# A change to a kernel

A Trainium2 kernel in Tile. Each change is traced through the code before it is run; then its result is given, and at the end why.

## The inputs

From the reference program:

~~~python
D_MODEL = 1024
BATCH = 1
SEQ = 512
DEPTH = 2
DEC_BATCH = 8
DEC_SEQ = 16
PAST_LEN = 512
CHUNK = 64
D_MIX = D_MODEL
D_LRU = D_MIX // 4
LRU_HEADS = 4
LRU_BLOCK = D_LRU // LRU_HEADS
CONV_W = 4
LRU_C = 8.0
D_SSM = D_MIX // 4
SSM_GROUP = 16
SSM_GROUPS = D_SSM // SSM_GROUP
SSM_STATE = 64
HEAD_DIM = 64
N_Q_HEADS = (D_MIX // 2) // HEAD_DIM
N_KV_HEADS = 2
GQA_GROUP = N_Q_HEADS // N_KV_HEADS
D_ATT = N_Q_HEADS * HEAD_DIM
D_KV = N_KV_HEADS * HEAD_DIM
WINDOW = 128
BAND_PREV = WINDOW // CHUNK
ROPE_THETA = 10000.0
D_IN = 2 * D_LRU + D_SSM + D_ATT + 2 * D_KV
D_FF = 4 * D_MODEL
RMS_EPS = 1e-6
NEG_INF = -1e30
kernel_name = "hybrid_rglru_s5_swa_stream_step"
F32 = jnp.float32
~~~

The reference program's inputs, by name, type and shape:

~~~text
x_prompt: float32 [1, 512, 1024]
x_sample: float32 [8, 16, 1024]
cache_conv_a: float32 [2, 8, 3, 256]
state_lru: float32 [2, 8, 256]
state_ssm_re: float32 [2, 8, 16, 64]
state_ssm_im: float32 [2, 8, 16, 64]
cache_k: float32 [2, 8, 128, 2, 64]
cache_v: float32 [2, 8, 128, 2, 64]
norm1: float32 [2, 1024]
w_in: float32 [2, 1024, 1536]
conv_w: float32 [2, 4, 256]
conv_b: float32 [2, 256]
w_rg: float32 [2, 4, 64, 64]
b_rg: float32 [2, 256]
w_ig: float32 [2, 4, 64, 64]
b_ig: float32 [2, 256]
lru_lambda: float32 [2, 256]
ssm_a_re: float32 [2, 16, 64]
ssm_a_im: float32 [2, 16, 64]
ssm_b_re: float32 [2, 16, 64, 16]
ssm_b_im: float32 [2, 16, 64, 16]
ssm_c_re: float32 [2, 16, 16, 64]
ssm_c_im: float32 [2, 16, 16, 64]
ssm_d: float32 [2, 256]
ssm_log_dt: float32 [2, 16]
w_glu: float32 [2, 256, 256]
b_glu: float32 [2, 256]
attn_sinks: float32 [2, 8]
w_out: float32 [2, 1024, 1024]
norm2: float32 [2, 1024]
w_up: float32 [2, 1024, 4096]
w_down: float32 [2, 4096, 1024]
norm_f: float32 [1024]
~~~

## The kernel

This version passes the check below. Parts that the changes do not touch are left out, as marked.

~~~python
import math
from contextlib import ExitStack
import numpy as np
import concourse.bass as bass
import concourse.tile as tile
from concourse import mybir
from concourse._compat import with_exitstack
from concourse.masks import make_identity
F32 = mybir.dt.float32
F32R = mybir.dt.float32r
I32 = mybir.dt.int32
AF = mybir.ActivationFunctionType
OP = mybir.AluOpType
AX = mybir.AxisListType
DM = 1024
NG = 320
DEPTH = 2
PAST = 512
_INS = [
    "x_prompt", "x_sample", "cache_conv_a", "state_lru", "state_ssm_re", "state_ssm_im", "cache_k", "cache_v",
    "norm1", "w_in", "conv_w", "conv_b", "w_rg", "b_rg", "w_ig", "b_ig", "lru_lambda",
    "ssm_a_re", "ssm_a_im", "ssm_b_re", "ssm_b_im", "ssm_c_re", "ssm_c_im", "ssm_d", "ssm_log_dt",
    "w_glu", "b_glu", "attn_sinks", "w_out", "norm2", "w_up", "w_down", "norm_f",
]
_OUTS = [
    ("yT", (2, 128, 8, 320)), ("coll", (2, 128, 2, 36)), ("send", (2, 128, 144)),
    ("kp", (2, 128, 128)), ("vp", (2, 128, 128)), ("ks", (2, 2, 128, 64)), ("vs", (2, 2, 128, 64)),
]
def _rope_tables():
# ... lines 30 to 32 left out
    for g in range(2):
        pos[g, :256] = 256 * g + np.arange(256)
        pos[g, 256:] = PAST + np.tile(np.arange(16), 4)
# ... lines 36 to 41 left out
def _cols(a):
    a = np.asarray(a)
    return a.reshape(-1, 128).T
_SM = ["norm1", "norm2", "conv_w", "conv_b", "b_rg", "b_ig", "lru_lambda", "ssm_d", "b_glu", "norm_f"]
def _layout(inputs):
    I = {n: np.asarray(inputs[n]) for n in _INS}
    A = {}
# ... lines 49 to 51 left out
    def tiles(w):
        return w.reshape(8, 128, -1, 128).transpose(2, 1, 0, 3)
# ... lines 54 to 56 left out
    orow = np.concatenate([np.arange(512), 512 + qcol - 768])
    A["w_in"] = np.stack([tiles(I["w_in"][l][:, ccol]) for l in range(DEPTH)])
    A["w_out"] = np.stack([tiles(I["w_out"][l][orow]) for l in range(DEPTH)])
    A["w_up"] = np.stack([tiles(I["w_up"][l]) for l in range(DEPTH)])
    A["w_down"] = np.stack([np.stack([tiles(I["w_down"][l][1024 * c:1024 * c + 1024]) for c in range(4)]) for l in range(DEPTH)])
    sm = [_cols(I[n]) for n in _SM]
    dup = lambda v: np.concatenate([v, v], 0)
    sm.append(dup(I["ssm_a_re"].reshape(32, 64).T))
    sm.append(dup(I["ssm_a_im"].reshape(32, 64).T))
    sm.append(np.broadcast_to(I["ssm_log_dt"].reshape(1, 32), (128, 32)))
    cc = np.concatenate([I["cache_conv_a"].reshape(48, 256), I["state_lru"].reshape(16, 256)], 0)
    sm.append(cc.reshape(64, 2, 128).transpose(2, 1, 0).reshape(128, 128))
    sk = I["attn_sinks"].reshape(2, 4, 2)
    sm.append(np.repeat(sk.transpose(2, 0, 1).reshape(2, 8), 64, 0))
    sm.append(np.repeat(I["attn_sinks"].T, 16, 0))
    st = np.concatenate([I["state_ssm_re"], I["state_ssm_im"]], -1)
    sm.append(st.transpose(3, 0, 1, 2).reshape(128, 256))
    A["sm"] = np.concatenate(sm, 1)
    br, bi = (I[n].transpose(0, 2, 1, 3).reshape(2, 64, 256) for n in ("ssm_b_re", "ssm_b_im"))
    cr, ci = (I[n].transpose(0, 3, 1, 2).reshape(2, 64, 256) for n in ("ssm_c_re", "ssm_c_im"))
    st = lambda u, v: np.concatenate([u, v], 1)
    A["bc"] = np.stack([st(br, bi), st(bi, br), st(cr, ci), st(ci, cr)], 2)
    gate = np.zeros((DEPTH, 128, 2, 2, 128), np.float32)
# ... lines 80 to 89 left out
def _returned(R):
# ... lines 91 to 95 left out
    conv_s, conv_p = coll[:, 9:33].reshape(2, 8, 3, 256), coll[:, 33:36].reshape(2, 1, 3, 256)
    send = R["send"].transpose(0, 2, 1)
    ss, sp = send[:, 0:128].reshape(2, 8, 16, 128), send[:, 128:144].reshape(2, 1, 16, 128)
    k_p = R["kp"].transpose(0, 2, 1).reshape(2, 1, 128, 2, 64)
    v_p = R["vp"].reshape(2, 1, 128, 2, 64)
# ... lines 101 to 105 left out
    def __init__(self, t):
        self.t = t
    def at(self, off, *shape, parts=128):
        n = 1
        for s in shape:
            n *= s
        v = self.t[0:parts, off:off + n]
        if len(shape) == 2:
            v = v.rearrange("p (a b) -> p a b", b=shape[1])
        elif len(shape) == 3:
            v = v.rearrange("p (a b c) -> p a b c", b=shape[1], c=shape[2])
        elif len(shape) == 4:
            v = v.rearrange("p (a b c d) -> p a b c d", b=shape[1], c=shape[2], d=shape[3])
        return v
@with_exitstack
def encoder_kernel(ctx: ExitStack, tc: tile.TileContext, a, o):
    nc = tc.nc
    PE, V, S, G = nc.tensor, nc.vector, nc.scalar, nc.gpsimd
    mm = PE.matmul
    tt = V.tensor_tensor
    act = S.activation
    def gcopy(out, in_):
        return G.tensor_scalar(out, in_, 1.0, 0.0, OP.mult, OP.add)
    def pool(name, bufs, **kw):
        return ctx.enter_context(tc.tile_pool(name=name, bufs=bufs, **kw))
# ... lines 131 to 136 left out
    def bank(tag):
        return pm.tile([128, 512], F32, tag=tag, name=tag, bufs=banks[tag])
    def bank3(tag, b, c):
        return bank(tag)[:, 0:b * c].rearrange("p (b c) -> p b c", c=c)
    def transpose(out, in_):
        n = in_.shape[0]
        PE.transpose(out, in_, ident[0:n, 0:n])
    def bigr():
        return big.tile([128, 8, 2, NG], F32R, tag="big", name="bigr")
    def bigf():
        return big.tile([128, 5192], F32, tag="big", name="bigf")
    ident = cst.tile([128, 128], F32, name="ident")
    make_identity(nc, ident)
    ones = cst.tile([128, 1], F32, name="ones")
    G.memset(ones, 1.0 / DM)
    act(cst.tile([128, 1], F32, name="early"), ones, AF.Exp)
    sgn = cst.tile([128, 1], F32, name="sgn")
    G.memset(sgn[0:64], -1.0)
    G.memset(sgn[64:128], 1.0)
    msg = cst.tile([128, 1], F32, name="msg")
    G.memset(msg[0:64], 1.0)
    G.memset(msg[64:128], -1.0)
    xT = cst.tile([128, 2, 8, NG], F32, name="xT")
    sm = cst.tile([128, a["sm"].shape[1]], F32, name="sm")
# ... lines 161 to 171 left out
    nskp = cst.tile([128, 2, 4], F32, name="nskp")
    nsks = cst.tile([128, 2], F32, name="nsks")
    hcols = cst.tile([128, 12], F32, name="hcols")
    l2sp = cst.tile([128, 2, 4], F32, name="l2sp")
    Mm = cst.tile([128, 8, 4, 16], F32, name="Mm")
    G.memset(Mm, 0.0)
    tab = cst.tile([128, 3840], F32, name="tab")
    setup = [bigf(), 0]
    def stile(parts, *shape):
        n = 1
        for v in shape:
            n *= v
        v = Carve(setup[0]).at(setup[1], *shape, parts=parts)
        setup[1] += n
        return v
    def dma(out, in_):
        return nc.sync.dma_start(out, in_)
    def wload(src, n):
        raw = wp.tile([128, 4, 128], F32, tag="raw", name="raw", bufs=4)
        dma(raw, src[:, 4 * n:4 * n + 4])
        return raw
    def wunit(src, raws=None):
        out = []
        for n in range(2):
            raw = raws[n] if raws else wload(src, n)
            h = wp.tile([128, 4, 128], F32R, tag="wh", name="wh")
            l = wp.tile([128, 4, 128], F32R, tag="wl", name="wl", bufs=4)
            act(h, raw, AF.Copy)
            tt(l, raw, h.bitcast(F32), OP.subtract)
            out.append((h, l))
        return out
    def wfull(src, raws=None):
        if raws:
            return raws
        l = wp.tile([128, 4, 128], F32R, tag="wl", name="wl", bufs=4).bitcast(F32)
        h = wload(src, 0)
        dma(l, src[:, 4:8])
        return h, l
    class Unit:
        def __init__(self, src, prods, norm=None, full=False, raws=None):
            self.src, self.prods, self.norm, self.full, self.raws = src, prods, norm, full, raws
            self.w = self.mid = None
        def load(self):
            if self.w is None:
                self.w = wfull(self.src, self.raws) if self.full else wunit(self.src, self.raws)
        def half(self, pt, m, n):
            for k in range(4 * n, 4 * n + 4):
                if self.full:
                    mm(pt, lhsT=self.w[n][:, k % 4], rhs=m[:, k], start=k == 0, stop=k == 7)
                else:
                    h, l = self.w[n]
                    mm(pt, lhsT=h[:, k % 4], rhs=m[:, k, 0], start=k == 0, stop=False)
                    mm(pt, lhsT=h[:, k % 4], rhs=m[:, k, 1], start=False, stop=False)
                    mm(pt, lhsT=l[:, k % 4], rhs=m[:, k, 0], start=False, stop=k == 7)
    def stream(items):
        items = list(items)
        units = [i for i in items if isinstance(i, Unit)]
        wait, late = [], []
        def clear(all_=False):
            for f in late:
                f()
            late.clear()
            while wait and (wait[0][0].norm is None or wait[0][0].norm.r is not None):
                unit, evac, pt = wait.pop(0)
                more = evac(pt)
                if more is not None:
                    late.append(more)
        for it in items:
            if not isinstance(it, Unit):
                it()
                continue
            it.load()
            n = units.index(it) + 1
            if n < len(units):
                units[n].load()
            for m, evac in it.prods:
                m = m() if callable(m) else m
                pt = bank("mm")[:, 0:NG]
                for half in range(2):
                    it.half(pt, m, half)
                    if half == 0:
                        if it.mid:
                            it.mid()
                            it.mid = None
                        clear()
                    yield
                wait.append((it, evac, pt))
            it.w = None
        clear()
        clear()
        assert not wait
    def run(*gens):
        for g in gens:
            for _ in g:
                pass
    def chain(*gens):
        for g in gens:
            yield from g
    def later(f):
        yield from f()
    def weave(steps, weights, fill, m):
        done, w, total = 0, 0, sum(weights)
        for v in weights:
            next(steps, None)
            w += v
            while done < int(w * m / total + 1e-6):
                next(fill, None)
                done += 1
    def turns(fill, m):
        for _ in range(m):
            next(fill, None)
    class Norm:
        def __init__(self, g, gain, full=False):
            self.g, self.gain, self.full = g, gain, full
            if full:
                c = Carve(bigf())
                self.h, self.sq = c.at(0, 8, NG), c.at(8 * NG, 8, NG)
            else:
                self.h = bigr() if gain is not None else None
            self.ss = tp.tile([128, NG], F32, tag="ss", name="ss", bufs=1)
            self.todo, self.r = [], None
        def scaled(self, k):
            x = xT[:, self.g, k]
            if self.full:
                V.tensor_scalar(self.h[:, k], x, self.gain(k), None, OP.mult)
            elif self.gain is not None:
                c = self.gain(k)
                act(self.h[:, k, 0], x, AF.Copy, scale=c)
                V.scalar_tensor_tensor(self.h[:, k, 1], x, c, self.h[:, k, 0].bitcast(F32), OP.mult, OP.subtract)
        def square(self, k):
            x = xT[:, self.g, k]
            if self.full and self.g == 0:
                act(self.sq[:, k], x, AF.Square)
                if k == 0:
                    V.tensor_scalar(self.sq[:, 0], self.sq[:, 0], 1e-6 * DM / 128, None, OP.add)
                self.todo.append((self.sq[:, k], k == 0, k == 7))
            elif k == 0:
                act(self.ss, x, AF.Square)
            else:
                sq = tp.tile([128, NG], F32, tag="sq", name="sq", bufs=1)
                tail = self.gain is None and k > 5
                if tail:
                    tt(sq, x, x, OP.mult)
                else:
                    act(sq, x, AF.Square)
                if k == 7 and tail:
                    self.todo.append((sq, False, True))
                elif k == 7 or tail:
                    V.scalar_tensor_tensor(self.ss, self.ss, 1e-6 * DM / 128, sq, OP.add, OP.add)
                    self.todo.append((self.ss, True, not tail))
                else:
                    G.tensor_tensor(self.ss, self.ss, sq, OP.add)
        def sums(self, v, start, stop):
            if start:
                self.bank = bank("fin")
            for i, t0 in enumerate((0, 128, 192)):
                mm(self.bank[:, 320 + i:321 + i], lhsT=v[:, t0:t0 + 128], rhs=ones, start=start and i == 0, stop=stop and i == 2)
        def flush(self):
            for t in self.todo:
                self.sums(*t)
            self.todo = []
        def add(self, k):
            self.scaled(k)
            self.square(k)
        def rsqrt(self):
            x = self.bank[:, 320:323]
            w = tp.tile([128, 2, 3], F32, tag="rsq", name="rsq", bufs=2)
            wi = tp.tile([128, 3], I32, tag="rsqi", name="rsqi", bufs=2)
# ... lines 340 to 350 left out
        def finish(self):
            with tc.high_priority():
                self.r = self.broadcast(self.rsqrt())
        def broadcast(self, y):
            b = self.bank[:, 0:NG]
            for i, (t0, p0) in enumerate(((0, 0), (128, 0), (256, 64))):
                n = 128 - p0
                mm(b[:, t0:t0 + n], lhsT=y[p0:128, i:i + 1].to_broadcast([n, 128]), rhs=ident[p0:128, p0:128], start=True, stop=True)
            r = tp.tile([128, NG], F32, tag="r", name="r", bufs=2)
            act(r, b, AF.Copy, scale=0.375)
            return r
    def small_prep():
        for n, name in enumerate(("b_rg", "b_ig", "b_glu")):
            V.tensor_scalar(hcols[:, 4 * n:4 * n + 4], cols[:, W[name]:W[name] + 4], 0.5, None, OP.mult)
        V.tensor_scalar(nskp, skp, -1.0, None, OP.mult)
        V.tensor_scalar(nsks, sks, -1.0, None, OP.mult)
# ... lines 367 to 382 left out
    def lru_const():
        lam = cols[:, W["lru_lambda"]:W["lru_lambda"] + 4]
        w = stile(128, 4, 4)
        z, z2, p, mx = (w[:, i] for i in range(4))
        both = stile(128, 2, 36)
        ab, y = both[:, 0, 0:4], both[:, 1, 0:4]
        V.tensor_scalar(mx, lam, -1.0, 0.0, OP.mult, OP.max)
        V.scalar_tensor_tensor(ab, lam, -1.0, lam, OP.mult, OP.min)
        V.tensor_copy(both[:, 0, 4:36], cT[:, 64:96])
        exp_small(both[:, 1], both[:, 0], 36)
        V.tensor_scalar(z, y, 2.0, None, OP.add)
        V.reciprocal(z, z)
        tt(z, z, y, OP.mult)
        tt(z2, z, z, OP.mult)
        V.tensor_scalar(p, z2, 1.0 / 15, 1.0 / 13, OP.mult, OP.add)
        for c in (1.0 / 11, 1.0 / 9, 1.0 / 7, 1.0 / 5, 1.0 / 3, 1.0):
            tt(p, p, z2, OP.mult)
            V.tensor_scalar(p, p, c, None, OP.add)
        tt(p, p, z, OP.mult)
        V.scalar_tensor_tensor(p, p, 2.0, mx, OP.mult, OP.add)
        V.tensor_scalar(l2sp[:, 0], p, -4.0, None, OP.mult)
        V.tensor_scalar(l2sp[:, 1], p, 2.0, None, OP.mult)
        return both[:, 1, 4:36]
    s5s = cst.tile([128, 9, 32], F32, name="s5s")
    AR, AIS, C4, S4, RHO, A4R, A4I, FR, FIS = (s5s[:, i] for i in range(9))
    def s5_small(dt):
        lr, li = cT[:, 0:32], cT[:, 32:64]
        w = stile(128, 13, 32)
        x, mag, th, k, r, ar, c1, sn, ai, den, t1, t2, nr = (w[:, i] for i in range(13))
        tt(x, lr, dt, OP.mult)
        exp_small(mag, x, 32)
        tt(th, li, dt, OP.mult)
        V.tensor_scalar(k, th, 0.15915494309189535, 12582912.0, OP.mult, OP.add)
        V.tensor_scalar(k, k, 12582912.0, None, OP.subtract)
        V.scalar_tensor_tensor(r, k, -6.28125, th, OP.mult, OP.add)
        V.scalar_tensor_tensor(r, k, -1.93500518798828125e-3, r, OP.mult, OP.add)
        V.scalar_tensor_tensor(r, k, -3.0199159819e-7, r, OP.mult, OP.add)
        V.tensor_scalar(r, r, -3.1415925, 3.1415925, OP.max, OP.min)
        act(sn, r, AF.Sin)
        act(ar, r, AF.Abs)
        V.tensor_scalar(ar, ar, -1.0, 1.57079632679, OP.mult, OP.add)
        act(c1, ar, AF.Sin)
        tt(AR, mag, c1, OP.mult)
        tt(ai, mag, sn, OP.mult)
        V.tensor_scalar(AIS, ai, sgn, None, OP.mult)
        tt(den, lr, lr, OP.mult)
        tt(t1, li, li, OP.mult)
        tt(den, den, t1, OP.add)
        V.reciprocal(den, den)
        V.tensor_scalar(nr, AR, -1.0, None, OP.add)
        tt(t1, nr, lr, OP.mult)
        tt(t2, ai, li, OP.mult)
        tt(t1, t1, t2, OP.add)
        tt(FR, t1, den, OP.mult)
        tt(t1, ai, lr, OP.mult)
        tt(t2, nr, li, OP.mult)
        tt(t1, t1, t2, OP.subtract)
        tt(t1, t1, den, OP.mult)
        V.tensor_scalar(FIS, t1, sgn, None, OP.mult)
        for _ in range(2):
            tt(t1, sn, c1, OP.mult)
            tt(t2, sn, sn, OP.mult)
            V.tensor_scalar(c1, t2, -2.0, 1.0, OP.mult, OP.add)
            V.tensor_scalar(sn, t1, 2.0, None, OP.mult)
        V.tensor_copy(C4, c1)
        V.scalar_tensor_tensor(S4, sn, -1.0, sgn.to_broadcast([128, 32]), OP.mult, OP.mult)
        tt(t1, mag, mag, OP.mult)
        tt(RHO, t1, t1, OP.mult)
        tt(A4R, RHO, C4, OP.mult)
        V.scalar_tensor_tensor(A4I, RHO, -1.0, S4, OP.mult, OP.mult)
    def cmul(eng, out, jout, wr, wis, z, jz, tmp, conj=False):
        A, B = (OP.subtract, OP.add) if conj else (OP.add, OP.subtract)
        eng.tensor_tensor(tmp, wis, jz, OP.mult)
        eng.tensor_tensor(out, wr, z, OP.mult)
        eng.tensor_tensor(out, out, tmp, A)
        if jout is not None:
            eng.tensor_tensor(tmp, wis, z, OP.mult)
            eng.tensor_tensor(jout, wr, jz, OP.mult)
            eng.tensor_tensor(jout, jout, tmp, B)
    def s5_const(L, K):
# ... lines 463 to 465 left out
        K["B"] = cst.tile([128, 8, 128], F32, name="Bm")
        K["C"] = cst.tile([128, 16, 4, 16], F32, name="Cm")
        K["M"] = Mm
        lay = lambda t: t[:, 16 * L:16 * L + 16]
        ar, ais, fr, fis = (lay(t).unsqueeze(2).to_broadcast([128, 16, 16]) for t in (AR, AIS, FR, FIS))
        pk = lambda t: t.rearrange("p (k r) c -> p k r c", r=2)
        bst, jb, r0, r1, tm = (c.at(256 * i, 16, 16) for i in range(5))
        Rp = c.at(1280, 8, 2, 4, 16)
        slot = lambda s: Rp[:, :, :, s]
        w4 = lambda t: pk(t)
        dma(c.at(0, 512), a["bc"][L, :, 0:2].rearrange("p a b -> p (a b)"))
        dma(c.at(3072, 512), a["bc"][L, :, 2:4].rearrange("p a b -> p (a b)"))
# ... lines 478 to 482 left out
        for q in range(2):
            b = bank3("sm", 4, 128)
            for i in range(4):
                transpose(b[:, i], Rp[:, 4 * q + i].rearrange("p r s c -> p (r s c)"))
            act(K["B"][:, 4 * q:4 * q + 4], b, AF.Copy)
        v0, v1, tm = (c.at(2304 + 256 * i, 16, 16) for i in range(3))
        cc, jc = (c.at(3072 + 256 * i, 16, 16) for i in range(2))
# ... lines 490 to 496 left out
        M = K["M"]
# ... lines 498 to 502 left out
        for p in (0, 64):
            act(M[p:p + 64, :, 3], b[p:p + 64, :, p // 64], AF.Copy)
            for t in range(3):
                dma(M[p:p + 16 * t + 16, :, t], M[p + 48 - 16 * t:p + 64, :, 3])
# ... lines 507 to 509 left out
        G.memset(s1[:, :, 0:1], 0.0)
        gcopy(cos[:, :, 1], lay(C4))
        gcopy(s1[:, :, 1], lay(S4))
        n = 2
        while n < 64:
# ... lines 515 to 524 left out
            t1, t2 = tmp[:, :, 0:m], tmp[:, :, 32:32 + m]
            cb, sb = cm_.to_broadcast([128, 16, m]), sm_.to_broadcast([128, 16, m])
            c0, s0 = cos[:, :, 1:n], s1[:, :, 1:n]
            c1, sd = cos[:, :, n + 1:2 * n], s1[:, :, n + 1:2 * n]
# ... lines 529 to 535 left out
        for t in (cos, s1):
            V.tensor_copy(t[:, :, 64:80].rearrange("p g (b n) -> p g b n", n=4),
                          t[:, :, 0:4].unsqueeze(2).to_broadcast([128, 16, 4, 4]))
        V.tensor_copy(rho, lay(RHO).unsqueeze(2).to_broadcast([128, 16, 80]))
        G.memset(rho[:, :, 0:1], 0.0)
        G.memset(rho[:, :, 64:80:4], 0.0)
    def layer_small(L, P):
        gg = cst.tile([128, 1024], F32, tag="gg", name="gg")
        dma(gg, a["gg"][L])
        P["bd"] = [gg[:, 256 * n:256 * n + 256].rearrange("p (t c) -> p t c", t=2) for n in range(2)]
        P["wglu"] = gg[:, 512:1024].rearrange("p (k c) -> p k c", k=2)
        P["s0"] = s0v[:, L]
        P["coll"] = cst.tile([128, 2, 36], F32, tag="coll", name="coll")
        P["send"] = cst.tile([128, 144], F32, tag="send", name="send")
        P["S5"] = {}
        yield from s5_const(L, P["S5"])
    def gelu2(eng, out, x):
        w = tp.tile([128, NG], F32, tag="gw", name="gw", bufs=1)
        act(w, x, AF.Square, scale=math.sqrt(0.044715))
        eng.scalar_tensor_tensor(w, w, 1.0, x, OP.add, OP.mult)
        act(w, w, AF.Tanh, scale=0.7978845608028654)
        V.scalar_tensor_tensor(out, w, 1.0, x, OP.add, OP.mult)
    class Proj:
        pass
    def in_alloc(q, *names):
        sh = {"uap": (2, 336), "ub": (2, NG), "q": (4, 256), "qS": (4, 4, 16), "ga": (2, NG), "kS": (64,), "vS": (64,)}
        for n in names:
            if not hasattr(q, n):
                setattr(q, n, tp.tile([128, *sh[n]], F32, tag=n, name=n, bufs=2 if n in ("ub", "q", "qS") else 1))
    def in_evac(L, P, g, q, kind, i, pt):
        r = q.r
        in_alloc(q, *{"ua": ("uap",), "k": ("kS",), "v": ("vS",), "q": ("q", "qS")}.get(kind, (kind,)))
        early = q.early[kind] if kind in q.early else 0
        if kind == "ub" and i < early:
            act(q.ub[:, i], pt, AF.Copy)
            G.tensor_tensor(q.ub[:, i], q.ub[:, i], r, OP.mult)
        elif kind == "ua" and i < early:
            u = q.uap[:, i]
            v = u[:, 259:335].rearrange("p (b t) -> p b t", t=19)[:, :, 3:19]
            act(u[:, 3:259], pt[:, 0:256], AF.Copy)
            act(v, pt[:, 256:320].rearrange("p (b t) -> p b t", t=16), AF.Copy)
            G.tensor_tensor(u[:, 3:259], u[:, 3:259], r[:, 0:256], OP.mult)
            G.tensor_tensor(v, v, r[:, 256:320].rearrange("p (b t) -> p b t", t=16), OP.mult)
        elif kind == "ua":
            u = q.uap[:, i]
            tt(u[:, 3:259], pt[:, 0:256], r[:, 0:256], OP.mult)
            tt(u[:, 259:335].rearrange("p (b t) -> p b t", t=19)[:, :, 3:19],
               pt[:, 256:320].rearrange("p (b t) -> p b t", t=16), r[:, 256:320].rearrange("p (b t) -> p b t", t=16), OP.mult)
        elif kind == "ub":
            tt(q.ub[:, i], pt, r, OP.mult)
        elif kind == "ga":
            t = tp.tile([128, NG], F32, tag="t", name="t", bufs=2)
            tt(t, pt, r, OP.mult)
            gelu2(V, q.ga[:, i], t)
        elif kind == "v":
            vT = tp.tile([128, NG], F32, tag="t", name="t", bufs=2)
            tt(vT, pt, r, OP.mult)
            gcopy(q.vS, vT[:, 256:320])
            def turn():
                b = bank3("sm", 2, 128)
                for j in range(2):
                    transpose(b[:, j], vT[:, 128 * j:128 * j + 128])
                act(kvs[L]["vt"][:, 2 * g:2 * g + 2], b, AF.Copy)
            return turn
        else:
            sw = tp.tile([128, NG], F32, tag="sw", name="sw", bufs=2)
            for p in range(0, 128, 64):
                act(sw[p:p + 32], pt[p + 32:p + 64], AF.Copy)
                act(sw[p + 32:p + 64], pt[p:p + 32], AF.Copy)
            G.tensor_tensor(sw, sw, q.sinr, OP.mult)
            if kind == "q":
                t = tp.tile([128, NG], F32, tag="t", name="t", bufs=2)
                tt(t, pt, q.cosr, OP.mult)
                tt(q.q[:, i], t[:, 0:256], sw[:, 0:256], OP.add)
                v4 = lambda z: z[:, 256:320].rearrange("p (b t) -> p b t", t=16)
                tt(q.qS[:, :, i], v4(t), v4(sw), OP.add)
            else:
                t = tp.tile([128, NG], F32, tag="t", name="t", bufs=2)
                tt(t, pt, q.cosr, OP.mult)
                tt(kvs[L]["kT"][:, 256 * g:256 * g + 256], t[:, 0:256], sw[:, 0:256], OP.add)
                tt(q.kS, t[:, 256:320], sw[:, 256:320], OP.add)
    kvs = {}
    def in_proj(L, g, norm, q, raws=None):
        w_in = a["w_in"][L]
        units = [("ua", 0), ("ua", 1), ("ub", 0), ("ub", 1), ("k", 0), ("v", 0)]
        units += [("q", i) for i in range(4)] + [("ga", 0), ("ga", 1)]
        order = (4, 5, 6, 7, 8, 9, 0, 1, 2, 3, 10, 11) if L == 0 and g == 0 else range(12)
        def begin():
            if g == 0:
                kvs[L] = {"kT": cst.tile([128, 512], F32, tag="kT", name="kT"), "vt": cst.tile([128, 4, 128], F32, tag="vt", name="vt")}
            q.early = {"ua": 2, "ub": 2} if L == 0 and g == 0 else {"ua": 2}
        def factors():
            norm.finish()
            q.r = norm.r
            cs = tp.tile([128, 2, NG], F32, tag="cs", name="cs", bufs=1)
            q.cosr, q.sinr = cs[:, 0], cs[:, 1]
            dma(cs, a["rope"][g])
            for t in (q.cosr, q.sinr):
                G.tensor_tensor(t, t, q.r, OP.mult)
        def evac(kind, i):
            def f(pt):
                with tc.high_priority():
                    return in_evac(L, None, g, q, kind, i, pt)
            return f
        items = [Unit(w_in[n], [(lambda: norm.h, evac(*units[n]))], norm, norm.full, raws if n == order[0] else None) for n in order]
        items[1].mid, items[2].mid = norm.flush, factors
        return [begin] + items
    def lru(L, P, g, q, mix, c):
        u = q.uap
        LP = 332
        us = u[:, :, 259:335].rearrange("p c (b t) -> p c b t", t=19)
        if g == 0:
            G.memset(u[:, :, 0:3], 0.0)
        else:
            gcopy(u[:, :, 0:3], P["coll"][:, :, 33:36])
        gcopy(us[:, :, :, 0:3], ccT[:, :, 24 * L + 12 * g:24 * L + 12 * g + 12].rearrange("p c (b t) -> p c b t", t=3))
        col = lambda name, n: cols[:, W[name] + n:W[name] + n + 1]
        x2, t2, i2 = (c.at(3200 + 2 * LP * n, 2, LP) for n in range(3))
        for ct in range(2):
            xc, t_, i_ = x2[:, ct], t2[:, ct], i2[:, ct]
            act(xc, u[:, ct, 0:LP], AF.Identity, scale=col("conv_w", 8 * L + ct), bias=col("conv_b", 2 * L + ct))
            for j in range(1, 4):
                V.scalar_tensor_tensor(xc, u[:, ct, j:j + LP], col("conv_w", 8 * L + 2 * j + ct), xc, OP.mult, OP.add)
            gcopy(P["coll"][:, ct, 9 + 12 * g:21 + 12 * g].rearrange("p (b t) -> p b t", t=3), us[:, ct, :, 16:19])
            gcopy(P["coll"][:, ct, 33:36], u[:, ct, 256:259])
        for ct in range(2):
            xc, t_, i_ = x2[:, ct], t2[:, ct], i2[:, ct]
            yield
            for n, dst in enumerate((t_, i_)):
                b = bank("sm")[:, 0:LP]
                mm(b, lhsT=P["bd"][n][:, ct], rhs=xc, start=True, stop=True)
                act(dst, b, AF.Tanh, scale=0.5, bias=hcols[:, 4 * n + 2 * L + ct:4 * n + 2 * L + ct + 1])
            V.scalar_tensor_tensor(i_, i_, 1.0, xc, OP.add, OP.mult)
            a_ = xc
            ns, sp = (l2sp[:, n, 2 * L + ct:2 * L + ct + 1] for n in range(2))
            act(a_, t_, AF.Exp, scale=ns, bias=ns)
            act(t_, t_, AF.Tanh, scale=sp, bias=sp)
        yield
        act(t2, t2, AF.Sqrt, scale=0.25)
        V.scalar_tensor_tensor(t2, x2, 1.0, t2, OP.add, OP.mult)
        tt(i2, i2, t2, OP.mult)
        G.memset(x2[:, :, 258:LP:19], 0.0)
        gcopy(i2[:, :, 258:LP:19], ccT[:, :, 48 + 8 * L + 4 * g:48 + 8 * L + 4 * g + 4])
        h = t2
        for ct in range(2):
            init = 0.0 if g == 0 else P["coll"][:, ct, 8:9]
            V.tensor_tensor_scan(h[:, ct], x2[:, ct], i2[:, ct], init, OP.mult, OP.add)
        gcopy(P["coll"][:, :, 8:9], h[:, :, 255:256])
        hs = h[:, :, 256:332].rearrange("p c (b t) -> p c b t", t=19)[:, :, :, 3:19]
        gcopy(P["coll"][:, :, 4 * g:4 * g + 4], hs[:, :, :, 15])
        ov = i2[:, :, 0:NG]
        G.tensor_tensor(ov[:, :, 0:256], h[:, :, 0:256], q.ga[:, :, 0:256], OP.mult)
        G.tensor_tensor(ov[:, :, 256:320].rearrange("p c (b t) -> p c b t", t=16), hs,
                        q.ga[:, :, 256:320].rearrange("p c (b t) -> p c b t", t=16), OP.mult)
        mix = mix()
        act(mix[:, 0:2, 0], ov, AF.Copy, scale=0.5)
        V.scalar_tensor_tensor(mix[:, 0:2, 1], ov, 0.5, mix[:, 0:2, 0].bitcast(F32), OP.mult, OP.subtract)
        if g == 1:
            dma(o["coll"][L], P["coll"])
    def s5(L, P, g, q, mix, c):
        K = P["S5"]
        u = q.ub
        D, J, Us, zz = c.at(0, 16, 80), c.at(1280, 16, 80), c.at(2560, 2, 4, 80), c.at(2560, 2, NG)
        f = lambda t: t.rearrange("p g n -> p (g n)")
        col = lambda name, n: cols[:, W[name] + n:W[name] + n + 1]
        bl, e, je = (tp.tile([128, 16, 5], F32, tag=n, name=n) for n in ("bl", "se", "sj"))
        cts = [(ct, slice(8 * ct, 8 * ct + 8)) for ct in range(2)]
        for ct, gs in cts:
# ... lines 704 to 707 left out
            for t in range(4):
                transpose(b[:, t], u[:, ct, t::4])
            act(u2.rearrange("p g t c -> p t g c"), b.rearrange("p t (g c) -> p t g c", c=16), AF.Copy)
        for ct, gs in cts:
            yield
# ... lines 713 to 717 left out
        for ct, gs in cts:
            yield
            d, jz = D[:, gs], J[:, gs]
            bs = [bank3("sm", 4, 80) for r in range(2)]
            for k in range(4):
                for r, p in enumerate((slice(0, 64), slice(64, 128))):
                    mm(bs[r][:, k], lhsT=K["B"][p, 4 * ct + k], rhs=Us[p, ct, k], start=True, stop=True)
            for r, b in enumerate(bs):
                ev = lambda t: t[:, r::2]
                act(ev(bl[:, gs]), b[:, :, 63:80:4], AF.Copy)
                sw = ev(jz)
                for h in range(2):
                    act(sw[64 * h:64 * h + 64], b[64 - 64 * h:128 - 64 * h], AF.Copy)
                tt(ev(d)[:, :, 1:80], b[:, :, 0:79], ev(K["cos"][:, gs])[:, :, 1:80], OP.mult)
        if g == 0:
            G.memset(D[:, :, 0:1], 0.0)
        else:
            gcopy(D[:, :, 0:1], P["send"][:, 128:144].unsqueeze(2))
        for ct, gs in cts:
            d, jz = D[:, gs], J[:, gs]
            cos, s1, rho = (K[n][:, gs] for n in ("cos", "s1", "rho"))
            G.tensor_tensor(jz[:, :, 0:79], jz[:, :, 0:79], s1[:, :, 1:80], OP.mult)
            G.tensor_tensor(d[:, :, 1:80], d[:, :, 1:80], jz[:, :, 0:79], OP.add)
            gcopy(d[:, :, 64:80:4].rearrange("p g b -> p b g"), P["s0"][:, 4 * g:4 * g + 4, gs])
            V.tensor_tensor_scan(f(d), f(rho), f(d), 0.0, OP.mult, OP.add)
            for h in range(2):
                act(jz[64 * h:64 * h + 64], d[64 - 64 * h:128 - 64 * h], AF.Copy)
            tt(d, d, cos, OP.mult)
            G.tensor_tensor(jz, jz, s1, OP.mult)
            tt(d, d, jz, OP.subtract)
        for ct, gs in cts:
            yield
            d = D[:, gs]
            y2 = c.at(1280 + 640 * ct, 4, 4, 32, parts=80)
            bs = [bank3("sm", 4, 64)[0:80] for r in range(2)]
            tc2 = lambda t: t.rearrange("p t c -> p (t c)")
            for k in range(4):
                for r, p in enumerate((slice(0, 64), slice(64, 128))):
                    mm(bs[r][:, k], lhsT=Us[p, ct, k], rhs=tc2(K["M"][p, 4 * ct + k]), start=k == 0, stop=False)
            for k in range(4):
                for r in range(2):
                    mm(bs[r][:, k], lhsT=d[:, 2 * k + r], rhs=tc2(K["C"][:, 8 * ct + 2 * k + r]), start=False, stop=k == 3)
            for r, b in enumerate(bs):
                act(y2[:, :, :, 16 * r:16 * r + 16], b.rearrange("p k (t c) -> p t k c", c=16), AF.Copy)
        for ct, gs in cts:
            y2 = c.at(1280 + 640 * ct, 4, 4, 32, parts=80)
            yield
            b = bank3("sm", 4, 80)
            for t in range(4):
                transpose(b[:, t], y2[:, t].rearrange("p k c -> p (k c)"))
            n4 = lambda t: t.rearrange("p (n t) -> p n t", t=4)
            V.scalar_tensor_tensor(n4(zz[:, ct]), n4(u[:, ct]), col("ssm_d", 2 * L + ct), b.rearrange("p t n -> p n t"), OP.mult, OP.add)
            gelu2(V, zz[:, ct], zz[:, ct])
        sl = D[:, :, 63:80:4]
        for h in range(2):
            act(je[64 * h:64 * h + 64], sl[64 - 64 * h:128 - 64 * h], AF.Copy)
        lay = lambda t: t[:, 16 * L:16 * L + 16].unsqueeze(2).to_broadcast([128, 16, 5])
        G.tensor_tensor(e, sl, lay(A4R), OP.mult)
        G.tensor_tensor(je, je, lay(A4I), OP.mult)
        G.tensor_tensor(e, e, je, OP.add)
        G.tensor_tensor(e, e, bl, OP.add)
        gcopy(P["send"][:, 128:144], e[:, :, 0])
        gcopy(P["send"][:, 64 * g:64 * g + 64].rearrange("p (b g) -> p g b", b=4), e[:, :, 1:5])
        sg = c.at(1280, 2, NG)
        yield
        for ct in range(2):
            b = bank("sm")[:, 0:NG]
            for k in range(2):
                mm(b, lhsT=P["wglu"][:, k, 128 * ct:128 * ct + 128], rhs=zz[:, k], start=k == 0, stop=k == 1)
            act(sg[:, ct], b, AF.Tanh, scale=0.25, bias=hcols[:, 8 + 2 * L + ct:9 + 2 * L + ct])
        V.scalar_tensor_tensor(sg, sg, 1.0, zz, OP.add, OP.mult)
        mix = mix()
        act(mix[:, 2:4, 0], sg, AF.Copy, scale=0.25)
        V.scalar_tensor_tensor(mix[:, 2:4, 1], sg, 0.25, mix[:, 2:4, 0].bitcast(F32), OP.mult, OP.subtract)
        if g == 1:
            dma(o["send"][L], P["send"])
    def attention(L, P, g, q, mix, c, cs, base):
        c, mix = c(), mix()
        kcT, p = c.at(0, 2, 2, 144), [c.at(640 + 288 * n, 2, 144) for n in range(2)]
        vc, pt = c.at(1280, 2, 2, 128), [c.at(640 + 288 * n, 2, 128) for n in range(2)]
        half = [slice(32 * n, 32 * n + 16) for n in range(2)]
        vn, pn = ([c.at(v, 2, 128)[h] for h in half] for v in (1792, 2048))
        sets = [[cs.at(base + 640 * n, 2, 320) for n in range(2)], [c.at(640 * n, 2, 320) for n in range(2)]]
        PTs = [c.at(1280 + 512 * n, 2, 256) for n in range(2)]
        kT, vt = kvs[L]["kT"], kvs[L]["vt"]
        def loads():
            for hf in range(2):
                dma(kcT[:, hf, :, 0:128], a["kc"][L, 2 * g + hf])
                dma(vc[:, hf], a["vc"][L, 2 * g + hf])
        def own():
            gcopy(kcT[:, :, :, 128:144], q.kS.rearrange("p (h b t) -> p h b t", t=16, h=2))
            b = bank3("sm", 4, 128)[0:16]
            for hf in range(2):
                for i in range(2):
                    transpose(b[:, 2 * hf + i], q.vS[:, 16 * (2 * hf + i):16 * (2 * hf + i) + 16])
            for hf in range(2):
                V.tensor_copy(vn[hf], b[:, 2 * hf:2 * hf + 2])
        def stores():
            dma(o["vs"][L, g], q.vS)
            dma(o["ks"][L, g], q.kS)
            if g == 1:
                dma(o["vp"][L], vt[:, 3])
                dma(o["kp"][L], kT[:, 384:512])
        def soft(b, x, sk, nsk, one):
            st4 = tp.tile([128, 5, 4], F32, tag="st4", name="st4", bufs=2)
            mx, nm, den, es, rd = (st4[:, n] for n in range(5))
            n2 = 2 * len(b)
            for m in range(len(b)):
                V.reduce_max(mx[:, 2 * m:2 * m + 2], b[m], axis=AX.X)
            if one:
                V.tensor_scalar(nm, mx, -0.125, nsk, OP.mult, OP.min)
            else:
                V.scalar_tensor_tensor(nm, mx, -0.125, nsk, OP.mult, OP.min)
            for n in range(n2):
                act(x[n // 2][:, n % 2], b[n // 2][:, n % 2], AF.Exp, scale=0.125, bias=nm[:, n:n + 1], accum_out=den[:, n:n + 1])
            if one:
                act(es, nm, AF.Exp, bias=sk)
            else:
                tt(es, sk, nm, OP.add)
                act(es, es, AF.Exp)
            tt(rd, den, es, OP.add)
            V.reciprocal(rd, rd)
            for n in range(n2):
                v = x[n // 2][:, n % 2]
                (G if n % 2 else V).tensor_scalar(v, v, rd[:, n:n + 1], None, OP.mult)
        def sprobs():
            bs = [bank3("sm", 2, 256) for hf in range(2)]
            for hf, b in enumerate(bs):
                for i in range(2):
                    for kv in range(2):
                        mm(b[64 * kv:64 * kv + 64, i, 0:144], lhsT=q.qS[64 * kv:64 * kv + 64, 2 * hf + i].rearrange("p i t -> p (i t)"),
                           rhs=kcT[64 * kv:64 * kv + 64, hf, i], start=True, stop=True)
            soft([b[:, :, 0:144] for b in bs], p, sks[:, L:L + 1], nsks[:, L:L + 1], True)
        def sturned(hf):
            b = bank3("sm", 4, 128)
            for n in range(2):
                transpose(b[:, n], p[hf][:, n, 0:128])
                transpose(b[0:16, 2 + n], p[hf][:, n, 128:144])
            act(pt[hf], b[:, 0:2], AF.Copy)
            V.tensor_copy(pn[hf], b[0:16, 2:4])
        def svalues(hf):
            b = bank3("sm", 2, 64)
            for n in range(2):
                for own_, (v, w) in enumerate(((vc[:, hf], pt[hf]), (vn[hf], pn[hf]))):
                    for kv in range(2):
                        ps = slice(64 * kv, 64 * kv + 64)
                        mm(b[ps, n], lhsT=v[:, n, ps], rhs=w[:, n, ps], start=own_ == 0, stop=own_ == 1)
            src = b.rearrange("p b (i q) -> p b i q", i=4)
            dst = mix[:, 4:8, :, 256 + 32 * hf:288 + 32 * hf].rearrange("p i h (b q) -> p b i h q", b=2)
            act(dst[:, :, :, 0], src, AF.Copy)
            tt(dst[:, :, :, 1], src, dst[:, :, :, 0].bitcast(F32), OP.subtract)
        def geo(cq):
            j, ch = 2 * g + cq // 2, cq % 2
            cc = 2 * j + ch
            nk = 64 * min(cc + 1, 3)
            return j, ((1,) if j == 0 else (0, 1)), nk, 64 * max(cc - 2, 0), 256 - nk, 64 - 64 * ch
# ... lines 874 to 888 left out
        def turned(cq, kv):
            j, kts, nk, k0, st, w0 = geo(cq)
            b = bank("sm").rearrange("p (t n q) -> p t n q", t=2, n=2)
            for kt in kts:
                for n in range(2):
                    transpose(b[:, kt, n], sets[cq % 2][kv][:, n, w0 + 128 * kt:w0 + 128 * kt + 128])
            t0 = kts[0]
            src = b[:, t0:2].rearrange("p t n q -> p t (n q)")
            if kv == 0:
                act(PTs[kv][:, t0:2], src, AF.Copy)
            else:
                V.tensor_copy(PTs[kv][:, t0:2], src)
        def values(cq):
            j, kts, nk, k0, st, w0 = geo(cq)
            b = bank("sm")[:, 0:256]
            for kv in range(2):
                for kt in kts:
                    mm(b[64 * kv:64 * kv + 64, :], lhsT=vt[:, j - 1 + kt, 64 * kv:64 * kv + 64], rhs=PTs[kv][:, kt],
                       start=kt == kts[0], stop=kt == 1)
            src = b.rearrange("p (i q) -> p i q", i=4)
            q0 = 64 * cq
            act(mix[:, 4:8, 0, q0:q0 + 64], src, AF.Copy)
            tt(mix[:, 4:8, 1, q0:q0 + 64], src, mix[:, 4:8, 0, q0:q0 + 64].bitcast(F32), OP.subtract)
        def turn(cq):
            for kv in range(2):
                turned(cq, kv)
        def urgent(f, *v):
            with tc.high_priority():
                f(*v)
        loads()
# ... lines 919 to 925 left out
        urgent(sturned, 0)
        yield
        urgent(sturned, 1)
        stores()
        yield
        urgent(svalues, 0)
        urgent(svalues, 1)
        yield
        urgent(probs, 1)
        yield
        for cq in range(4):
            urgent(turn, cq)
            yield
            if cq < 2:
                urgent(probs, cq + 2)
                yield
            urgent(values, cq)
            yield
    TURNS = {False: "A0 L3 S1 S1 L1 S1 S1 L1 S2 S6 A1 A1 L6 A2 A1 A1 A1 A1 S2 A1 A1 S2 A1 A1 S3 A1 A1 S3 A1 A1 S2 A1 A1".split(),
             True: "A1 A1 A1 A1 A1 A1 A1 A1 L4 A1 A1 L1 A1 S1 S1 L1 A1 A2 S1 S1 A1 A1 S2 S6 A1 L6 A1 A1 S2 S2 S2 S2 S2".split()}
    WEIGHTS = {k: [int(t[1:]) for t in v] for k, v in TURNS.items()}
    def mixers(L, P, g, q, out, scratch=None):
        c = Carve(bigf() if scratch is None else scratch)
        mix = []
        def gens(n):
            if not mix:
                mix.append(bigr())
            return mix[0]
        out["mix"] = gens
        ca = []
        def catt():
            if not ca:
                ca.append(Carve(tp.tile([128, 2304], F32, tag="att", name="att")))
            return ca[0]
        G3 = {"L": lru(L, P, g, q, lambda: gens(0), c), "S": s5(L, P, g, q, lambda: gens(0), c),
              "A": attention(L, P, g, q, lambda: gens(0), catt, c, 3200 if scratch is None else 1280)}
        for t in TURNS[scratch is not None]:
            next(G3[t[0]], None)
            yield
        for v in G3.values():
            assert next(v, "end") == "end"
    def out_tile(L, g, k, pt, norm):
        tt(xT[:, g, k], xT[:, g, k], pt, OP.add)
        if norm is not None:
            norm.add(k)
    def out_proj(L, g, mix, hm):
        def begin():
            hm[g] = Norm(g, lambda k: cols[:, W["norm2"] + 8 * L + k:W["norm2"] + 8 * L + k + 1])
        evac = lambda k: lambda pt: out_tile(L, g, k, pt, hm[g])
        return [begin] + [Unit(a["w_out"][L, k], [(lambda: mix["mix"](0), evac(k))]) for k in range(8)]
    mark = {}
    def up_evac(norm, am, f, pt):
        t = tp.tile([128, NG], F32, tag="t", name="t", bufs=2)
        V.scalar_tensor_tensor(t, pt, 0.0, norm.r, OP.max, OP.mult)
        act(t, t, AF.Square)
        mark["pool"] = gcopy(am[:, f, 0], t)
        mark["dve"] = tt(am[:, f, 1], t, am[:, f, 0].bitcast(F32), OP.subtract)
    def mlp(L, c, gs, hm, nxt=None, norms=None, fresh=()):
        am = {}
        def begin():
            for g in gs:
                am[g] = bigr()
        def up(g, f):
            return (lambda: hm[g].h, lambda pt: up_evac(hm[g], am[g], f, pt))
        def down(g, k):
            def evac(pt):
                if k == 0 and nxt:
                    norms[g] = nxt(g)
                out_tile(L, g, k, pt, norms[g] if nxt else None)
            return (lambda: am[g], evac)
        ups = [Unit(a["w_up"][L, 8 * c + f], [up(g, f) for g in gs], hm[gs[0]] if fresh and f < 3 else None) for f in range(8)]
        items = [begin] + ups + [Unit(a["w_down"][L, c, k], [down(g, k) for g in gs]) for k in range(8)]
        for g in fresh:
            ups[1].mid, ups[2].mid = (lambda g=g: hm[g].flush()), (lambda g=g: hm[g].finish())
        return items
    n1 = lambda L: (lambda k: cols[:, 8 * L + k:8 * L + k + 1])
    norms = {}
    def first(g):
        norms[g] = Norm(g, n1(0), full=True)
        raws = []
        for k in range(0, 8, 2):
            dma(xT[:, g, k:k + 2], a["x"][g, :, k:k + 2])
            if g == 0 and k < 4:
                raws.append(wload(a["w_in"][0, 4], k // 2))
        for k in range(8):
            norms[g].add(k)
        return raws
    def finals(g):
        for k in range(8):
            c = cols[:, W["norm_f"] + k:W["norm_f"] + k + 1]
            act(xT[:, g, k], xT[:, g, k], AF.Copy, scale=c)
        norms[g].finish()
        r = norms[g].r
        b = norms[g].bank[:, 0:NG]
        for k in range(8):
            if k % 3 == 2:
                G.tensor_tensor(xT[:, g, k], xT[:, g, k], r, OP.mult)
            else:
                V.scalar_tensor_tensor(xT[:, g, k], xT[:, g, k], 0.375, b, OP.mult, OP.mult)
            if k % 2:
                dma(o["yT"][g, :, k - 1:k + 1], xT[:, g, k - 1:k + 1])
    ctx.enter_context(tc.manual_schedule(engines={mybir.EngineType.PE}))
    warm = bank("fin")
    for _ in range(12):
        mm(warm[:, 0:128], lhsT=Mm[:, 0:2].rearrange("p a b c -> p (a b c)"), rhs=Mm[:, 0:2].rearrange("p a b c -> p (a b c)"), start=True, stop=True)
    dma(sm[:, 0:80], a["sm"][:, 0:80])
    raws = first(0)
    P = {}
    q, m = [Proj(), Proj()], [{}, {}]
    A = stream(in_proj(0, 0, norms[0], q[0], raws))
    turns(A, 2)
    dma(sm[:, 80:], a["sm"][:, 80:])
    small_prep()
    s5_small(lru_const())
    small = layer_small(0, P)
    next(small)
    first(1)
    turns(A, 10)
    M = mixers(0, P, 0, q[0], m[0], setup[0])
    tw = WEIGHTS[True]
    F = chain(A, stream(in_proj(0, 1, norms[1], q[1])))
    weave(M, tw[0:9], F, 9)
    run(small)
    weave(M, tw[9:], F, 19)
    tw = WEIGHTS[False]
    for L in range(DEPTH):
        last = L == DEPTH - 1
        if L:
            F = stream(in_proj(L, 1, norms[1], q[1]))
            turns(F, 10)
        M = mixers(L, P, 1, q[1], m[1])
        hm = {}
        F = chain(F, stream(out_proj(L, 0, m[0], hm)), later(lambda: stream(mlp(L, 0, (0,), hm, fresh=(0,)))))
        weave(M, tw, F, 58 if L else 52)
        run(M, F)
        run(stream(out_proj(L, 1, m[1], hm)))
        run(stream(mlp(L, 0, (1,), hm, fresh=(1,))))
        F = stream(mlp(L, 1, (0, 1), hm))
        turns(F, 16)
        if not last:
            P = {}
            small = layer_small(L + 1, P)
            with tc.issue_after(mark["pool"].ins), tc.issue_after(mark["dve"].ins):
                next(small)
        run(F)
        F = stream(mlp(L, 2, (0, 1), hm))
        if not last:
            weave(small, [1, 1], F, 40)
        run(F)
        nxt = (lambda g: Norm(g, None)) if last else (lambda g: Norm(g, n1(L + 1)))
        norms = {}
        F = stream(mlp(L, 3, (0,), hm, nxt, norms))
        if last:
            run(F)
            items = mlp(L, 3, (1,), hm, nxt, norms)
            items[2].mid, items[4].mid = norms[0].flush, lambda: finals(0)
            run(stream(items))
        else:
            run(F)
            q, m = [Proj(), Proj()], [{}, {}]
            F = stream(in_proj(L + 1, 0, norms[0], q[0]))
            turns(F, 10)
            M = mixers(L + 1, P, 0, q[0], m[0])
            F = chain(F, stream(mlp(L, 3, (1,), hm, nxt, norms)))
            weave(M, tw, F, 46)
            run(M, F)
    norms[1].flush()
    finals(1)
def _build(arrays):
    import concourse.bacc as bacc
    nc = bacc.Bacc("TRN2", target_bir_lowering=False, num_devices=1)
    a, o = {}, {}
    for name, v in arrays.items():
        a[name] = nc.dram_tensor(name, v.shape, mybir.dt.from_np(v.dtype), kind="ExternalInput").ap()
    for name, shape in _OUTS:
        o[name] = nc.dram_tensor(name, shape, F32, kind="ExternalOutput").ap()
    with tile.TileContext(nc, schedule_with_timeline_sim=True) as tc:
        encoder_kernel(tc, a, o)
    return nc
def kernel(**inputs):
    from concourse.bass_utils import run_bass_kernel_spmd as _run
    arrays = _layout(inputs)
    nc = _build(arrays)
    r = _run(nc, [arrays], core_ids=[0])
    return _returned(r.results[0])
~~~

## The check

Each version is built for the chip and then run in the instruction-level simulator with its race detector on. The run must end, and the outputs must be finite and agree with the reference within bounds. A version can fail by a data race, a semaphore race, a deadlock, NaN or inf, wrong values, a read of memory that it has not written, or a refusal by the build. The simulator fills memory that was never written with NaN and refuses most reads of bytes that still belong to an earlier tile. Tile gives a tile its slot at its first write; tiles of one tag take their slots in the order in which the code first writes them, while other ready work may be reordered; a deadlock over slots is found when the kernel is built.

## Change 1, to the kernel above

~~~diff
--- before.py
+++ after.py
@@ -611,15 +611,15 @@
                 tt(q.qS[:, :, i], v4(t), v4(sw), OP.add)
             else:
                 t = tp.tile([128, NG], F32, tag="t", name="t", bufs=2)
-                tt(t, pt, q.cosr, OP.mult)
+                mark["k"] = tt(t, pt, q.cosr, OP.mult)
                 tt(kvs[L]["kT"][:, 256 * g:256 * g + 256], t[:, 0:256], sw[:, 0:256], OP.add)
                 tt(q.kS, t[:, 256:320], sw[:, 256:320], OP.add)
-    kvs = {}
+    kvs, mark = {}, {}
     def in_proj(L, g, norm, q, raws=None):
         w_in = a["w_in"][L]
         units = [("ua", 0), ("ua", 1), ("ub", 0), ("ub", 1), ("k", 0), ("v", 0)]
         units += [("q", i) for i in range(4)] + [("ga", 0), ("ga", 1)]
-        order = (4, 5, 6, 7, 8, 9, 0, 1, 2, 3, 10, 11) if L == 0 and g == 0 else range(12)
+        order = (5, 0, 1, 4, 6, 7, 8, 9, 2, 3, 10, 11) if L == 0 and g == 0 else range(12)
         def begin():
             if g == 0:
                 kvs[L] = {"kT": cst.tile([128, 512], F32, tag="kT", name="kT"), "vt": cst.tile([128, 4, 128], F32, tag="vt", name="vt")}
@@ -630,8 +630,9 @@
             cs = tp.tile([128, 2, NG], F32, tag="cs", name="cs", bufs=1)
             q.cosr, q.sinr = cs[:, 0], cs[:, 1]
             dma(cs, a["rope"][g])
-            for t in (q.cosr, q.sinr):
-                G.tensor_tensor(t, t, q.r, OP.mult)
+            with tc.high_priority():
+                for t in (q.cosr, q.sinr):
+                    G.tensor_tensor(t, t, q.r, OP.mult)
         def evac(kind, i):
             def f(pt):
                 with tc.high_priority():
@@ -768,16 +769,6 @@
             n4 = lambda t: t.rearrange("p (n t) -> p n t", t=4)
             V.scalar_tensor_tensor(n4(zz[:, ct]), n4(u[:, ct]), col("ssm_d", 2 * L + ct), b.rearrange("p t n -> p n t"), OP.mult, OP.add)
             gelu2(V, zz[:, ct], zz[:, ct])
-        sl = D[:, :, 63:80:4]
-        for h in range(2):
-            act(je[64 * h:64 * h + 64], sl[64 - 64 * h:128 - 64 * h], AF.Copy)
-        lay = lambda t: t[:, 16 * L:16 * L + 16].unsqueeze(2).to_broadcast([128, 16, 5])
-        G.tensor_tensor(e, sl, lay(A4R), OP.mult)
-        G.tensor_tensor(je, je, lay(A4I), OP.mult)
-        G.tensor_tensor(e, e, je, OP.add)
-        G.tensor_tensor(e, e, bl, OP.add)
-        gcopy(P["send"][:, 128:144], e[:, :, 0])
-        gcopy(P["send"][:, 64 * g:64 * g + 64].rearrange("p (b g) -> p g b", b=4), e[:, :, 1:5])
         sg = c.at(1280, 2, NG)
         yield
         for ct in range(2):
@@ -789,6 +780,16 @@
         mix = mix()
         act(mix[:, 2:4, 0], sg, AF.Copy, scale=0.25)
         V.scalar_tensor_tensor(mix[:, 2:4, 1], sg, 0.25, mix[:, 2:4, 0].bitcast(F32), OP.mult, OP.subtract)
+        sl = D[:, :, 63:80:4]
+        for h in range(2):
+            act(je[64 * h:64 * h + 64], sl[64 - 64 * h:128 - 64 * h], AF.Copy)
+        lay = lambda t: t[:, 16 * L:16 * L + 16].unsqueeze(2).to_broadcast([128, 16, 5])
+        G.tensor_tensor(e, sl, lay(A4R), OP.mult)
+        G.tensor_tensor(je, je, lay(A4I), OP.mult)
+        G.tensor_tensor(e, e, je, OP.add)
+        G.tensor_tensor(e, e, bl, OP.add)
+        gcopy(P["send"][:, 128:144], e[:, :, 0])
+        gcopy(P["send"][:, 64 * g:64 * g + 64].rearrange("p (b g) -> p g b", b=4), e[:, :, 1:5])
         if g == 1:
             dma(o["send"][L], P["send"])
     def attention(L, P, g, q, mix, c, cs, base):
@@ -973,7 +974,6 @@
             hm[g] = Norm(g, lambda k: cols[:, W["norm2"] + 8 * L + k:W["norm2"] + 8 * L + k + 1])
         evac = lambda k: lambda pt: out_tile(L, g, k, pt, hm[g])
         return [begin] + [Unit(a["w_out"][L, k], [(lambda: mix["mix"](0), evac(k))]) for k in range(8)]
-    mark = {}
     def up_evac(norm, am, f, pt):
         t = tp.tile([128, NG], F32, tag="t", name="t", bufs=2)
         V.scalar_tensor_tensor(t, pt, 0.0, norm.r, OP.max, OP.mult)
@@ -1006,7 +1006,7 @@
         for k in range(0, 8, 2):
             dma(xT[:, g, k:k + 2], a["x"][g, :, k:k + 2])
             if g == 0 and k < 4:
-                raws.append(wload(a["w_in"][0, 4], k // 2))
+                raws.append(wload(a["w_in"][0, 5], k // 2))
         for k in range(8):
             norms[g].add(k)
         return raws
@@ -1038,9 +1038,11 @@
     small_prep()
     s5_small(lru_const())
     small = layer_small(0, P)
-    next(small)
+    turns(A, 8)
+    with tc.issue_after(mark["k"].ins):
+        next(small)
     first(1)
-    turns(A, 10)
+    turns(A, 2)
     M = mixers(0, P, 0, q[0], m[0], setup[0])
     tw = WEIGHTS[True]
     F = chain(A, stream(in_proj(0, 1, norms[1], q[1])))
~~~

### Trace

1. The hunks in order.
 - `in_evac`: the `k` branch stores its first product in `mark["k"]`.
 - `kvs, mark = {}, {}`: `mark` is created earlier. The later `mark = {}` is removed.
 - `in_proj`: `order` for L=0, g=0 goes from (4,5,6,7,8,9,0,1,2,3,10,11) to (5,0,1,4,6,7,8,9,2,3,10,11).
 - `factors`: the two Pool products on `cs` become high priority.
 - `s5`: the state block (`sl`, `je`, `e`, writes of `P["send"]`) moves below the `mix` writes.
 - `first`: `raws` come from `w_in[0,5]`.
 - Main line: `next(small)` moves behind `turns(A, 8)` and into `issue_after(mark["k"].ins)`. Then come `first(1)` and `turns(A, 2)`.
 - `TURNS`, `WEIGHTS` and both `weave` calls are not in the diff.

2. Are the preloaded weights those of the first unit? `raws if n == order[0] else None` gives them to n=5, and `wload(a["w_in"][0, 5], k // 2)` loads exactly unit 5, halves 0 and 1. They match.

3. When does each unit of A get evacuated? In `stream`, unit index j does its halves in turns 2j+1 and 2j+2. `wait.append((it, evac, pt))` runs on the resume after turn 2j+2, and `clear()` in the next unit's half 0 evacuates it, so in turn 2j+3 if `norm.r` is set.
 - `items[2].mid` = `factors` sets `norm.r` in turn 5, just before `clear()`. That pops v and ua0.
 - New order by index: v 0, ua0 1, ua1 2, k 3, q0 4, q1 5, q2 6, q3 7, ub0 8, ub1 9, ga0 10, ga1 11.
 - Evacuations: ua1 in turn 7, k in turn 9, q0 in 11, q1 in 13, q2 in 15, q3 in 17.

4. Is `mark["k"]` set at `mark["k"].ins`? By then 2 + 8 = 10 turns have run and k was evacuated in turn 9. The key exists. Its form, `tt(...)` with `.ins`, is that of `mark["dve"]`.

5. Can the new edge make a cycle? It puts the DVE instructions of `next(small)` behind the k product. That product needs its matmuls (PE, issued before), `q.cosr` (DMA, Pool, `norm.r`) and a `t` slot. Of the two `t` slots, vT took one and k takes the other, so neither waits for `small`. The matmuls read `norm.h`, which `first(0)` wrote. Nothing printed on that path comes from `small`; part of `s5_const` is left out.

6. Does the moved block in `s5` still find its data? `sl` lies in D, floats 0 to 1279 of `c`. Between the old and new places the code writes `sg` at 1280 to 1919 and `mix`. The sets of attention with base 1280 occupy 1280 to 2559. D is left alone, `bl` is a tile of its own, and `dma(o["send"][L], P["send"])` still follows the writes. This move is harmless.

7. Does the high priority in `factors` matter? It alters only scheduler choice. The products read `cs` after its DMA and `q.r` after `finish()`, both tracked. The values stay.

8. The mixers start after turn 12 in both versions. Is q complete by the time attention reads it? In `sprobs`, `lhsT=q.qS[64 * kv:64 * kv + 64, 2 * hf + i].rearrange("p i t -> p (i t)")` takes one batch entry of `qS` (shape 4, 4, 16) with all four i. The write is `tt(q.qS[:, :, i], v4(t), v4(sw), OP.add)`, one i per q unit. All four q evacuations must be traced first.

9. Where is `sprobs` traced? Lines 919 to 925 are left out, but the yields can be counted.
 - `TURNS[True]` has A tokens 8 + 2 + 1 + 2 + 2 + 1 + 2 = 18, and `assert next(v, "end") == "end"` requires exactly 18 yields.
 - From `urgent(sturned, 0)` on there are 4 yields before the loop, 2·4 in it, and 2 for cq < 2: 14 in all. So 4 yields come before `sturned(0)`, which therefore runs in A step 5.
 - The transposes in `sturned` read `p[hf]`, which only `sprobs` writes, through `soft`. `sprobs` is traced in step 5 or earlier, wherever the unseen lines put it.

10. How many turns of F precede step 5? `weave(M, tw[0:9], F, 9)` has weights eight 1s and a 4, total 12. After step s, `done` = int(9s/12): steps 1 to 4 give 0, 1, 2, 3. So turns 13, 14 and 15 have run before step 5.
 - By step 3, a likely place of `sprobs`, only turn 13 has run: q0 and q1 are evacuated.
 - By step 5, q0, q1 and q2 are evacuated (turn 15). q3 needs turn 17, the fifth F turn, and int(5.25) = 5 comes only after step 7.

11. Cross-check with the passing order: q3 had index 5 and evacuation in turn 13, the first F turn, traced after step 2. A `sprobs` in steps 3 to 5 found all four parts. The count fits the passing code and is broken by the new order, since ua0 and ua1 now precede the q units.

12. Could Tile repair this by reordering? Dependencies follow traced order. The read of `qS[:, :, 3]` comes before its only write, so the later write becomes a write after a read and waits for the matmul. PE is also in `manual_schedule`, hence in traced order.
 - Do the bytes hold anything? The slot of `qS` is given at q0's sum into `q.qS[:, :, 0]`, its first write. This is the first `qS` tile, with no write to columns i = 3 before the read, so never-written bytes are read, which the simulator fills with NaN. On every schedule the read sees no q3.
 - By shape, `probs(0)` likely has the same trouble with `q.q`; its body is left out.

13. Does anything else starve? The ub evacuations move to turns 19 and 21. The first S token of `TURNS[True]` follows 8 A, L4, A1 A1, L1 and A1, so `s5` starts in the second weave, behind `weave(..., 9)` (turn 21) and `run(small)`. The lru step L4 reads `uap`, evacuated by turn 7. Both are in time.

14. Weighing: weights, mark, edge, priority and the s5 move all hold. The deciding fault is the `qS` read in `sprobs` before q3's evacuation, certain on every schedule. The forecast is a read of memory never written, with NaN in the scores as the nearest alternative label.

Verdict before the run: it reads memory that it has not written, or goes out of bounds (chance of passing: 4 in 100).

### Result

The version read memory that it had not written, or went out of bounds.

~~~text
RuntimeError: Attempt to read data for sbuf tensor qS_468 (id: 63) accessed memory that's partially uninitialized
~~~

## Trying a fix

Steps 8 to 12 found it: qS_468 is read by sprobs before the q3 evacuation in turn 17 writes its i = 3 columns. The repair must trace that turn before the mixers. Moving five turns from the first weave does so and keeps the changed order.

~~~diff
--- before.py
+++ after.py
@@ -1043,9 +1043,9 @@
         next(small)
     first(1)
-    turns(A, 2)
+    turns(A, 7)
     M = mixers(0, P, 0, q[0], m[0], setup[0])
     tw = WEIGHTS[True]
     F = chain(A, stream(in_proj(0, 1, norms[1], q[1])))
-    weave(M, tw[0:9], F, 9)
+    weave(M, tw[0:9], F, 4)
     run(small)
     weave(M, tw[9:], F, 19)
~~~

Now 2 + 8 + 7 = 17 turns precede the mixers, so all four parts of q.q and q.qS are written before any attention step. The first weave adds 4 and still ends at turn 21, so ub, ga and everything in the second weave keep their places. No tile is added. What remains is a slot cycle or an ordering fault in the left-out part of s5_const behind the new edge, which looks unlikely. Chance of passing: 88 in 100.

The patched version passed the check.

The run confirms the cure: all four q evacuations are now traced before the mixers. The patched version was not run on a chip. It gives up the interleaving of five A turns with the first attention steps in the PE order, and none of the change. The forecast's "ub, ga and everything in the second weave keep their places" is false for ub0: its turn 19 moves from after step 9 to after step 6. Its "The repair must trace that turn before the mixers" is too strict: the turn has to be traced before `sprobs`, whose call is in left-out lines.

## Why change 1 failed

A read depends only on writes traced before it, so every q evacuation must be traced before `sprobs`. The rule comes from step 12; it holds on any schedule. Before the change `("q", 3)` stood at index 5, so turn 13, the first turn of F, which the weave traced after step 2.

A chip would be harmed (not run): the matmul would use stale bytes as q, since the only write is traced after the read.

The trace in hindsight. The forecast was right, and by the real cause. Steps 3, 8, 9 and 10 decided it, and apart from the yield count in step 9 the numbers they use hold on a recount, as does turn 21 in step 13. Step 9 is too strong: it says that the assert "requires exactly 18 yields". `next(G3[t[0]], None)` tolerates a generator that ends at its last token or earlier, as `lru` does at its last, with 3 yields for 4 tokens, so the assert only rules out more than 18. With at most 18 yields, at most 4 come before `sturned(0)`, which is traced in step 5 or earlier, so the conclusion stands. Step 10's "a likely place of `sprobs`" rests on left-out lines, though the bound by step 5 suffices. Step 13's "The ub evacuations move to turns 19 and 21" is false: ub0 and ub1 stand at index 8 and 9 in both orders, so change 1 leaves their turns where they were. Step 12's claim about `probs(0)` is a guess from a left-out body, which neither run settles. The patched version keeps the moved `s5` block, `mark["k"]`, the `issue_after` edge and the priority in `factors`, so steps 4 to 7 are supported in the simulator, though no run tested these hunks alone.

To carry over. When a change reorders the units of a generator that is interleaved by fixed turn counts, recount for each consumer the turn in which its last producer is evacuated, and compare it with the turns spent before that consumer is traced.
